# A change to a kernel

A Trainium2 kernel in raw Bass. Each change is traced through the code before it is run; then its result is given, and at the end why.

## The inputs

From the reference program:

~~~python
D_MODEL = 1024
BATCH = 1
SEQ = 512
DEPTH = 2
GRID_W = 64
CTX_LEN = 256
EPS = 1e-6
F32 = jnp.float32
HEAD_DIM = 64
GROUP_W = D_MODEL // 2
D_FF = 256 * ((8 * D_MODEL // 3 + 255) // 256)
N_MOD = 9
NA_HEADS = GROUP_W // HEAD_DIM
NA_WIN_R = 8
NA_WIN_C = 16
NA_QBLK = 16
NA_STRIP = NA_QBLK + NA_WIN_C
SSD_HEADS = GROUP_W // HEAD_DIM
SSD_P = HEAD_DIM
SSD_GROUPS = 2
SSD_STATE = 128
SSD_CONV = 4
SSD_CHUNK = 128
SSD_CONV_CH = GROUP_W + 2 * SSD_GROUPS * SSD_STATE
LRU_W = GROUP_W
LRU_BLOCKS = LRU_W // HEAD_DIM
LRU_BS = LRU_W // LRU_BLOCKS
LRU_CONV = 4
LRU_C = 8.0
DIFF_HEADS = GROUP_W // (2 * HEAD_DIM)
DIFF_QBLK = 128
ROPE_BASE = 10000.0
AB_SPLITS = (GROUP_W, GROUP_W, GROUP_W, GROUP_W, SSD_CONV_CH, 2 * SSD_HEADS)
AB_IN = sum(AB_SPLITS)
CD_SPLITS = (LRU_W, LRU_W, GROUP_W, GROUP_W, GROUP_W)
CD_IN = sum(CD_SPLITS)
kernel_name = 'hybrid_na_ssd_rglru_diffattn_prefix_dit'
~~~

The reference program's inputs, by name, type and shape:

~~~text
x: float32 [1, 512, 1024]
c: float32 [1, 1024]
ctx: float32 [1, 256, 1024]
c_ctx: float32 [1024]
w_mod: float32 [2, 1024, 9216]
b_mod: float32 [2, 9216]
norm_g: float32 [2, 3, 1024]
ffn_w1: float32 [2, 2, 1024, 2816]
ffn_w3: float32 [2, 2, 1024, 2816]
ffn_w2: float32 [2, 2, 2816, 1024]
ab_w_in: float32 [1, 1024, 3088]
ab_w_out: float32 [1, 1024, 1024]
na_q_g: float32 [1, 64]
na_k_g: float32 [1, 64]
na_rpb: float32 [1, 8, 15, 31]
ssd_conv_w: float32 [1, 4, 1024]
ssd_conv_b: float32 [1, 1024]
ssd_dt_bias: float32 [1, 2, 8]
ssd_a_log: float32 [1, 2, 8]
ssd_d: float32 [1, 8]
ssd_norm_g: float32 [1, 512]
cd_w_in: float32 [1, 1024, 2560]
cd_w_out: float32 [1, 1024, 1024]
lru_conv_w: float32 [1, 4, 512]
lru_conv_b: float32 [1, 512]
lru_wa: float32 [1, 2, 8, 64, 64]
lru_ba: float32 [1, 2, 512]
lru_wx: float32 [1, 2, 8, 64, 64]
lru_bx: float32 [1, 2, 512]
lru_lambda: float32 [1, 2, 512]
diff_q_g: float32 [1, 64]
diff_k_g: float32 [1, 64]
diff_lambda: float32 [1, 4, 64]
diff_subln_g: float32 [1, 128]
~~~

## The kernel

This version passes the check below. Parts that the changes do not touch are left out, as marked.

~~~python
from contextlib import ExitStack
import numpy as np
import concourse.bass as bass
import concourse.mybir as mybir
from concourse.alu_op_type import AluOpType as ALU
F32 = mybir.dt.float32
F32R = mybir.dt.float32r
ACT = mybir.ActivationFunctionType
AX = mybir.AxisListType
P = 128
D = 1024
NLAT, NCTX = 512, 256
# ... lines 13 to 58 left out
def build(nc, dr, upto=99):
    ctx = ExitStack()
    with ctx:
# ... lines 62 to 135 left out
        SET = (TB, SQ)
        sL = [[at(f"sL{s}{d}", [P, 512], SET[s] + 512 * d) for d in range(2)] for s in range(2)]
        sE = [[at(f"sE{s}{d}", [P, 512], SET[s] + 1024 + 512 * d) for d in range(2)] for s in range(2)]
# ... lines 139 to 177 left out
        G = [ctx.enter_context(nc.psum_tensor(f"G{s}", [P, 1024], F32)) for s in range(2)]
# ... lines 179 to 181 left out
        def sem(name):
            return ctx.enter_context(nc.semaphore(name))
# ... lines 184 to 225 left out
        r_mm, d_ready, l_ready, e_ready, m_ready, xdt_ready, y_mm, y_read, gz_done = (
            sem(n) for n in ("r_mm", "d_ready", "l_ready", "e_ready", "m_ready", "xdt_ready", "y_mm", "y_read", "gz_done"))
# ... lines 228 to 335 left out
        def _(pe):
# ... lines 337 to 340 left out
            def gemm_step(slot, k, nk, rh, rl, segs):
                W, L = wh[slot][:, k * P:(k + 1) * P], wl[slot][:, k * P:(k + 1) * P]
                for a, b, _s in segs:
                    pe.matmul(G[slot][:, a:b], W, rh[:, k, a:b], start=(k == 0), stop=False)
                for a, b, _s in segs:
                    pe.matmul(G[slot][:, a:b], W, rl[:, k, a:b], start=False, stop=False)
                for a, b, _s in segs:
                    mm = pe.matmul(G[slot][:, a:b], L, rh[:, k, a:b], start=False, stop=(k == nk - 1))
# ... lines 349 to 421 left out
            def na_pe():
# ... lines 423 to 436 left out
                def scores(u):
                    h, bank = u % 8, G[0][:, 512 * (u % 2):512 * (u % 2) + 512]
# ... lines 439 to 455 left out
                def turn(u):
# ... lines 457 to 459 left out
                    for c in range(4):
                        mm = pe.transpose(G[1][:, 512 * (u % 2) + P * c:512 * (u % 2) + P * c + P],
# ... lines 462 to 468 left out
                        pe.wait_ge(o_read, u - 1)
                    for c in range(4):
                        if u < 32:
                            g, w_, first, last = (2 * (u // 8) + c if c < 2 else 6 + c), 0, c == 0, c == 3
                        else:
                            g, w_, first, last = 8 + c % 2, c // 2, c % 2 == 0, c % 2 == 1
                        mm = pe.matmul(o[:, 64 * w_:64 * w_ + 64], nsT[u % 2][:, P * c:P * c + P],
                                       vtile(g)[:, 64 * h:64 * h + 64], start=first, stop=last)
                    mm.then_inc(pv_done, 1)
                def turn_out(gi):
                    pe.wait_ge(o_read, min(8 * gi + 8, NU))
                    if gi >= 2:
                        pe.wait_ge(na_cat, gi - 1)
                    else:
                        pe.wait_ge(vs_ready, 10)
                    for c in range(4):
                        mm = pe.transpose((B6, B7)[gi % 2][:, P * c:P * c + P], onorm[gi % 2][:, P * c:P * c + P],
                                          cst("ident"))
                    mm.then_inc(ot_done, 1)
                pe.wait_ge(kq_done, 8)
                for it in range(NU + 4):
                    if it < NU:
                        scores(it)
                    if it < 4:
                        pe.wait_ge(vs_ready, 10)
                        for _q in range(2):
                            pe.matmul(B7[:, 0:384], cst("ident"), con[:, 0:384], start=True, stop=True)
                    if 0 <= it - 2 < NU:
                        turn(it - 2)
                    if 0 <= it - 3 < NU:
                        values(it - 3)
                    if it >= 12 and (it - 12) % 8 == 0 and (it - 12) // 8 < 4:
                        turn_out((it - 12) // 8)
                turn_out(4)
                turn_out(5)
            def ssd_pe():
                pe.wait_ge(cv_ready, 8)
                for q in range(9):
                    if q < 2:
                        pe.wait_ge(na_cat, 5 + q)
                    else:
                        pe.wait_ge(tk_ready, q - 1)
                    for c in range(4):
                        tt = q if q < 6 else 2 * (q - 6) + c // 2
                        src = cv[:, c if q < 6 else 4 + c % 2, P * tt:P * tt + P]
                        mm = pe.transpose((B6, B7)[q % 2][:, P * c:P * c + P], src, cst("ident"))
                    mm.then_inc(tk_done, 1)
                pe.wait_ge(dt_set, 1)
                pe.wait_ge(o_read, NU)
                aout = NP[:, 0:96].rearrange("p (t c) -> p t c", c=16)
                pe.matmul(aout[:, :, 0:8], cst("trif"), dA[:, :, 0:8], start=True, stop=True)
                pe.matmul(aout[:, :, 8:16], cst("trib"), dA[:, :, 8:16], start=True, stop=True)
                pe.matmul(NP[:, 512:608], cst("ones"), dA[:].rearrange("p t c -> p (t c)"), start=True, stop=True
                          ).then_inc(acs_mm, 1)
                pe.wait_ge(tk_ready, 9)
                pe.wait_ge(pt_ready, NU)
                for s in range(5):
                    for d in range(2):
                        e = 2 * s + d
                        tt = (FWD_SEQ, BWD_SEQ)[d][s]
                        pe.wait_ge(xw_ready, e + 1)
                        if s:
                            pe.wait_ge(h_set, e - 1)
                        for g in range(2):
                            mm = pe.matmul(G[1][:, 512 * d + 256 * g:512 * d + 256 * g + 256],
                                           bst[:, tt, P * g:P * g + P], xw[e % 2][:, 256 * g:256 * g + 256],
                                           start=True, stop=True)
                        mm.then_inc(st_mm, 1)
                def prep_y(u):
                    tt, g, st = u // 2, u % 2, u % 2
                    if u < 2:
                        if u == 0:
                            pe.wait_ge(tk_ready, 9)
                            pe.wait_ge(p_ready, NU)
                        else:
# ... lines 544 to 549 stand in the diff
                    for d in range(2):
                        for hh_ in range(4):
                            col = 8 * d + 4 * g + hh_
                            mm = pe.matmul(G[st][:, 512 * d + P * hh_:512 * d + P * hh_ + P],
                                           dA[:, tt, col:col + 1].to_broadcast([P, P]), cst(("trif", "trib")[d]),
                                           start=True, stop=True)
                    mm.then_inc(r_mm, 1)
                def y(u):
                    tt, g, st = u // 2, u % 2, u % 2
                    pe.wait_ge(m_ready, 2 * (u + 1))
                    pe.wait_ge(xdt_ready, 4 * (u + 1))
                    if u == 0:
                        pe.wait_ge(tm_set, 1)
                        pe.wait_ge(dend_set, 2)
                        pe.wait_ge(h_set, 10)
                    if g == 0 and tt >= 2:
                        pe.wait_ge(y_read, tt - 1)
                    for hh_ in range(4):
                        h = 4 * g + hh_
                        o = NP[64 * (h % 2):64 * (h % 2) + 64, 512 * (tt % 2) + P * (h // 2):512 * (tt % 2) + P * (h // 2) + P]
                        terms = [(xdt[st][d][:, 64 * hh_:64 * hh_ + 64], sL[st][d]) for d in range(2)]
                        for d in range(2):
                            pos = (FWD_SEQ, BWD_SEQ)[d].index(tt)
                            if pos:
                                terms.append((hst[d][pos - 1][:, 64 * h:64 * h + 64], sE[st][d]))
                        for q, (lh, rh_) in enumerate(terms):
                            mm = pe.matmul(o, lh, rh_[:, P * hh_:P * hh_ + P], start=(q == 0), stop=(q == len(terms) - 1))
                    mm.then_inc(y_mm, 1)
                prep_y(0)
                for u in range(12):
                    if u + 1 < 12:
                        prep_y(u + 1)
                    y(u)
                pe.wait_ge(y_read, 6)
                for c in range(4):
                    pe.wait_ge(gsq_done, c + 1)
                    for a, e, _s in SEGS:
                        mm = pe.matmul(NP[:, a:e], cst("ones"), sqg[c % 2][:, a:e], start=(c == 0), stop=(c == 3))
                    mm.then_inc(gn_sum, 1)
            def ab_out_pe():
                def ready(k):
                    if k == 0:
                        pe.wait_ge(na_cat, 6)
# ... lines 593 to 598 stand in the diff
            def ab_pe():
                norm(1, SEGS)
                ab_in_pe()
                na_pe()
                ssd_pe()
                ab_out_pe()
            def cd_in_pe():
                for c in range(CD_IN_T):
                    if c == 0:
                        gemm_pair(CD, xh, xl, SEGS, lambda k: pe.wait_ge(xn_ready, 32 + k + 1))
                    if c >= 2:
                        gemm(CD + c, c % 2, (CD + c) // 2, KC, xh, xl, LSEG if 8 <= c < 12 or c >= 16 else SEGS)
                    if 4 <= c < 7:
                        for tt in (2 * c - 8, 2 * c - 7):
                            if tt >= 2:
                                pe.wait_ge(v2_ready, tt - 1)
                            if tt == 0:
                                for s in range(2):
                                    pe.wait_ge(psum_free[s], (CD + 4) // 2)
                            for q in range(4):
                                mm = pe.transpose((B6, B7)[tt % 2][:, P * q:P * q + P], vT2[:, q, P * tt:P * tt + P],
                                                  cst("ident"))
                            mm.then_inc(v2_done, 1)
                    i = c - 5
                    if 0 <= i < 8:
                        pe.wait_ge(kq_sq, 8 + i + 1)
                        pe.wait_ge(kq_ln, 8 + i)
                        for a, e, _s in (SEGS if i < 4 else LSEG):
                            mm = pe.matmul(NP[:, a:e], cst("blk"), sq[i % 2][:, a:e], start=True, stop=True)
                        mm.then_inc(kq_sum, 1)
                    i = c - 7
                    if 0 <= i < 8:
                        pe.wait_ge(kq_done, 8 + i + 1)
                        if i < 2:
                            pe.wait_ge(v2_ready, 6)
                        else:
                            pe.wait_ge(t2_set, i - 1)
                        src = k2[:, i, 0:NLAT] if i < 4 else q2[:, i - 4, :]
                        pe.matmul((B6, B7)[i % 2], cst("swap"), src, start=True, stop=True).then_inc(rope_mm, 1)
            def cd_mid_pe():
                for s in range(2):
                    pe.wait_ge(psum_free[s], CDO // 2)
                pe.wait_ge(lruw_landed, 16)
                pe.wait_ge(rope_done, 8)
                def gates(p_):
                    if p_:
                        pe.wait_ge(p2_ready, 8 * p_)
                    else:
                        pe.wait_ge(cv_ready, 12)
                    for d in range(2):
                        for g in range(2):
                            if d:
                                pe.wait_ge(gate_sig, 4 * p_ + 1 + g)
                            for a, e, _s in SEGS:
                                mm = pe.matmul(G[g][:, a:e], lruw[:, 8 * g + 4 * d + p_, :], xc[:, p_, a:e],
                                               start=True, stop=True)
                            mm.then_inc(gate_mm, 1)
                def scores(a):
                    qt, h = a // 4, a % 4
                    for s in range(2):
                        if a % 4 == 0:
                            pe.wait_ge(gate_sig, 4 * (a // 4) + 3 + s)
                        else:
                            pe.wait_ge(p2_ready, 2 * a + s - 1)
                        hp = slice(64 * s, 64 * s + 64)
                        for b_, e, _s in SEGS:
                            mm = pe.matmul(G[s][:, b_:e], q2[hp, h, P * qt:P * qt + P], k2[hp, h, b_:e], start=True, stop=True)
                        mm.then_inc(s2_done, 1)
                def turn(a):
                    pe.wait_ge(w_done, a + 1)
                    if a:
                        pe.wait_ge(wt_ready, a)
                    for k in range(NT):
                        mm = pe.transpose(NP[:, P * k:P * k + P], wb[a % 2][:, P * k:P * k + P], cst("ident"))
# ... lines 673 to 713 left out
            for j in PE_MINI:
# ... lines 715 to 718 left out
                for k in range(KC):
                    mm = pe.matmul(G[0][:, 2 * j:2 * j + 2], mini[j][:, k * P:(k + 1) * P], sc[:, k, :],
# ... lines 721 to 740 left out
        def _(act):
# ... lines 742 to 762 left out
            def up(b, hb, look, mods, ns):
                def pair(i, nk, mods=None, more=False):
# ... lines 765 to 768 left out
                    act.activation(g1s[:, 0:ns], G[0][:, 0:ns], ACT.Silu).then_inc(psum_free[0], 1)
# ... lines 770 to 802 left out
            def norm(n, ns):
# ... lines 804 to 807 left out
                act.activation(rstd[:, 0:ns], sq[0][:, 0:ns], ACT.Exp, scale=-0.5).then_inc(rstd_ready, 1)
# ... lines 809 to 819 left out
            def ab_in_act():
                def rs(i):
# ... lines 822 to 828 left out
                    act.activation(rstd[:], ssq[:], ACT.Exp, scale=-0.5).then_inc(kq_rs, 1)
                def silu_conv(i):
                    act.wait_ge(conv_done, i + 1)
                    for a, e, o in ((0, NLAT, 0), (NLAT, T, 3)):
                        ins = act.activation(cv[:, i, a:e], cb[i % 2][:, a + o:e + o], ACT.Silu,
                                             bias=pr("scb")[:, i:i + 1])
                    ins.then_inc(cv_ready, 1)
                for c in range(AB_IN_T):
                    t, s = AB + c, c % 2
                    split_hi(t + 2, s, (t + 2) // 2, KC)
                    if c == 3:
                        act.wait_ge(wdt_landed, 16)
                        act.activation(wdh[:], wdt[:], ACT.Copy).then_inc(wdt_hi, 1)
                        act.activation(ea[:, 0, :], pr("alog"), ACT.Exp).then_inc(dt_exp, 1)
                    if 4 <= c < 12:
                        i = c - 4
                        act.wait_ge(psum_free[s], t // 2 + 1)
                        if i >= 2:
                            act.wait_ge(kq_sum, i - 1)
                        act.activation(sq[i % 2][:], kq[:, i, :], ACT.Square).then_inc(kq_sq, 1)
                        if i:
                            rs(i - 1)
                    if c == 12:
                        rs(7)
                        act.wait_ge(pad_zero, 1)
                    if 12 <= c < 20:
                        i = c - 12
                        act.wait_ge(mm_done, t + 1)
                        if i >= 2:
                            act.wait_ge(conv_done, i - 1)
                        act.activation(pad[i % 2][:, 2:2 + NLAT], G[s][:, 0:NLAT], ACT.Copy)
                        act.activation(pad[i % 2][:, 517:517 + NCTX], G[s][:, NLAT:T], ACT.Copy).then_inc(psum_free[s], 1)
                        if i:
                            silu_conv(i - 1)
                    if c == 14:
                        act.wait_ge(dt_abs, 1)
                        act.activation(dte[:], dtu[:], ACT.Exp, scale=-1.0).then_inc(dt_exp, 1)
                    if c == 20:
                        silu_conv(7)
                    if c >= 20:
                        act.wait_ge(mm_done, t + 1)
                        act.activation(zs[:, c - 20, :], G[s][:, 0:T], ACT.Silu).then_inc(psum_free[s], 1)
            def na_act():
                for g in range(10):
                    act.wait_ge(vt_done, g + 1)
                    act.activation(vtile(g), (B6, B7)[g % 2], ACT.Copy).then_inc(vs_ready, 1)
                def expo(u):
                    act.wait_ge(nmax_ready, u + 1)
                    if u >= 2:
                        act.wait_ge(tr_done, u - 1)
                    st = nst[:, u % 4, :]
                    if u < 32:
                        act.activation(nsP[u % 2][:], nsS[u % 2][:], ACT.Exp, bias=st[:, 0:1], accum_out=st[:, 2:3]
                                       ).then_inc(p_ready, 1)
                    else:
                        for w_ in range(2):
                            r = slice(256 * w_, 256 * w_ + 256)
                            ins = act.activation(nsP[u % 2][:, r], G[0][:, 512 * (u % 2) + 256 * w_:512 * (u % 2) + 256 * w_ + 256],
                                                 ACT.Exp, bias=st[:, w_:w_ + 1], accum_out=st[:, 2 + w_:3 + w_])
                        ins.then_inc(p_ready, 1)
                def copy_pt(u):
                    act.wait_ge(tr_done, u + 1)
                    if u >= 2:
                        act.wait_ge(pv_done, u - 1)
                    act.activation(nsT[u % 2][:], G[1][:, 512 * (u % 2):512 * (u % 2) + 512], ACT.Copy).then_inc(pt_ready, 1)
                def out_hi(gi):
                    act.wait_ge(ot_done, gi + 1)
                    src = (B6, B7)[gi % 2].rearrange("p (c t) -> p c t", c=4)
                    act.activation(cat_view(xh, gi), src if gi >= 4 else src.rearrange("p c (r w) -> p c r w", w=16),
                                   ACT.Copy).then_inc(cat_hi, 1)
                for it in range(NU + 4):
                    if it < NU:
                        expo(it)
                    if 0 <= it - 2 < NU:
                        copy_pt(it - 2)
                    if it >= 13 and (it - 13) % 8 == 0 and (it - 13) // 8 < 4:
                        out_hi((it - 13) // 8)
                out_hi(4)
                out_hi(5)
            def ssd_act():
                for q in range(9):
                    act.wait_ge(tk_done, q + 1)
                    dst = xst[:, q, :] if q < 6 else bst[:, 2 * (q - 6):2 * (q - 6) + 2, :].rearrange("p t c -> p (t c)")
                    act.activation(dst, (B6, B7)[q % 2], ACT.Copy).then_inc(tk_ready, 1)
                act.wait_ge(tm_set, 1)
                act.activation(dend[:], tm[:], ACT.Exp).then_inc(dend_set, 1)
# ... lines 915 to 928 stand in the diff
                    if c >= 2:
                        act.wait_ge(gn_sum, c - 1)
                    act.activation(sqg[c % 2][:], gy[:, c, :], ACT.Square).then_inc(gsq_done, 1)
                act.wait_ge(gn_sum, 4)
                act.activation(lng[:], NP[:, 0:T], ACT.Ln, bias=eps[:, 0:1], scale=1.0 / 512).then_inc(gn_ln, 1)
                act.wait_ge(gn_ln, 1)
                act.activation(rsg[:], lng[:], ACT.Exp, scale=-0.5).then_inc(gn_rs, 1)
                for c in range(4):
                    act.wait_ge(vg_ready, c + 1)
                    act.activation(xh[:, 4 + c, :], vg[c % 2][:], ACT.Copy).then_inc(gcat_hi, 1)
            def cd_in_act():
                def rs(i):
                    ns = T if i < 4 else NLAT
                    act.wait_ge(kq_sum, 8 + i + 1)
                    act.wait_ge(kq_rs, 8 + i)
                    act.activation(ssq[:, 0:ns], NP[:, 0:ns], ACT.Ln, bias=eps[:, 0:1], scale=1.0 / HD).then_inc(kq_ln, 1)
                    act.wait_ge(kq_ln, 8 + i + 1)
                    act.wait_ge(kq_done, 8 + i)
                    act.activation(rstd[:, 0:ns], ssq[:, 0:ns], ACT.Exp, scale=-0.5).then_inc(kq_rs, 1)
                def add_bias(i):
                    act.wait_ge(conv_done, 8 + i + 1)
                    for a, e, o in ((0, NLAT, 0), (NLAT, T, 3)):
                        ins = act.activation(xc[:, i, a:e], cb[i % 2][:, a + o:e + o], ACT.Identity,
                                             bias=pr("lcb")[:, i:i + 1])
                    ins.then_inc(cv_ready, 1)
                for c in range(CD_IN_T):
                    t, s = CD + c, c % 2
                    split_hi(t + 2, s, (t + 2) // 2, KC)
                    if c == 2:
                        act.wait_ge(dl_set, 1)
                        act.activation(coef[:, 1, :], coef[:, 0, :], ACT.Exp, scale=-1.0).then_inc(coef_exp, 1)
                        act.wait_ge(dl_set, 3)
                        act.activation(dl[:, 2:4], dl[:, 0:2], ACT.Exp).then_inc(dl_exp, 1)
                    if 4 <= c < 7:
                        for tt in (2 * c - 8, 2 * c - 7):
                            act.wait_ge(v2_done, tt + 1)
                            act.activation(vtok[:, tt, :], (B6, B7)[tt % 2], ACT.Copy).then_inc(v2_ready, 1)
                    if 4 <= c < 12:
                        i = c - 4
                        act.wait_ge(psum_free[s], t // 2 + 1)
                        if i >= 2:
                            act.wait_ge(kq_sum, 8 + i - 1)
                        if i < 4:
                            act.activation(sq[i % 2][:], k2[:, i, :], ACT.Square).then_inc(kq_sq, 1)
                        else:
                            act.activation(sq[i % 2][:, 0:NLAT], q2[:, i - 4, :], ACT.Square).then_inc(kq_sq, 1)
                        if i:
                            rs(i - 1)
                    if c == 12:
                        rs(7)
                        act.wait_ge(pad_zero, 2)
                    if 12 <= c < 16:
                        i = c - 12
                        act.wait_ge(mm_done, t + 1)
                        if i >= 2:
                            act.wait_ge(conv_done, 8 + i - 1)
                        act.activation(pad[i % 2][:, 2:2 + NLAT], G[s][:, 0:NLAT], ACT.Copy)
                        act.activation(pad[i % 2][:, 517:517 + NCTX], G[s][:, NLAT:T], ACT.Copy).then_inc(psum_free[s], 1)
                        if i:
                            add_bias(i - 1)
                    if c == 16:
                        add_bias(3)
                    if c >= 16:
                        act.wait_ge(mm_done, t + 1)
                        act.activation(gate[:, c - 16, :], G[s][:, 0:NLAT], ACT.Gelu_apprx_tanh).then_inc(psum_free[s], 1)
            def cd_mid_act():
                act.wait_ge(coef_set, 1)
                def gates(p_):
                    for d in range(2):
                        for g, (dst, bias) in enumerate(((lR, "lba"), (lI, "lbx"))):
                            act.wait_ge(gate_mm, 4 * p_ + 2 * d + g + 1)
                            if p_:
                                act.wait_ge(lru_h, p_)
                            act.activation(dst[d][:], G[g][:, 0:T], ACT.Sigmoid, bias=pr(bias)[:, 4 * d + p_:4 * d + p_ + 1]
                                           ).then_inc(gate_sig, 1)
                def decay(p_):
                    for d in range(2):
                        e = 4 * d + p_
                        act.wait_ge(gate_sig, 4 * p_ + 2 * d + 1)
                        act.activation(lA[d][:], lR[d][:], ACT.Exp, scale=coef[:, 6, e:e + 1]).then_inc(lru_a, 1)
# ... lines 1009 to 1017 left out
                def att(a):
                    if a < NA2:
                        for s in range(2):
# ... lines 1021 to 1023 left out
                            act.activation(pb[a % 2][s][:], G[s][:, 0:T], ACT.Exp, bias=st2[:, a % 4, s:s + 1],
# ... lines 1025 to 1051 left out
                act.activation(hrs[:], hsq[:, 1, :], ACT.Exp, scale=-0.5).then_inc(rr_ready, 1)
# ... lines 1053 to 1091 left out
        def _(dve):
            chained = [0]
            def chain(ins):
                chained[0] += 1
                ins.then_inc(dve_chain, 1)
# ... lines 1097 to 1118 left out
            def up(b, hb, look, mods, ns):
                def pair(i, nk):
# ... lines 1121 to 1127 left out
                    dve.tensor_tensor(hf[:, 0:ns], g1s[:, 0:ns], G[1][:, 0:ns], ALU.mult).then_inc(psum_free[1], 1)
# ... lines 1129 to 1141 left out
            def down(d, look, same, n, segs):
                for i in range(DOWN // 2):
                    for s in range(2):
                        t = d + 2 * i + s
                        dve.wait_ge(mm_done, t + 1)
                        for a, b, c in segs:
                            j = 2 * i + s
                            ins = dve.scalar_tensor_tensor(x[:, j, a:b], G[s][:, a:b], modG[:, n, j, c:c + 1],
                                                           x[:, j, a:b], ALU.mult, ALU.add)
                        ins.then_inc(psum_free[s], 1)
# ... lines 1152 to 1184 left out
            def norm(n, segs):
# ... lines 1186 to 1193 left out
                for j in range(KC):
# ... lines 1195 to 1198 left out
                    for a, b, c in segs:
                        ins = dve.tensor_scalar(yn[j % 2][:, a:b], vn[j % 2][:, a:b], modA[:, n, j, c:c + 1],
                                                M[:, c0 + j, c:c + 1], ALU.mult, ALU.add)
                    ins.then_inc(aff_done, 1)
# ... lines 1203 to 1219 left out
            def ab_in_dve():
# ... lines 1221 to 1227 left out
                def conv(i):
# ... lines 1229 to 1233 left out
                    for k in range(4):
                        tap = pr("scw")[:, 4 * i + k:4 * i + k + 1]
                        if k == 0:
                            ins = dve.tensor_scalar(dst[:], src[:, 0:771], tap, None, ALU.mult)
                        else:
                            ins = dve.scalar_tensor_tensor(dst[:], src[:, k:k + 771], tap, dst[:], ALU.mult, ALU.add)
                        if k < 3:
                            ins.then_inc(conv_tap, 1)
                            dve.wait_ge(conv_tap, 3 * i + k + 1)
                    ins.then_inc(conv_done, 1)
                for c in range(AB_IN_T):
                    t, s = AB + c, c % 2
                    if c < 12:
                        dve.wait_ge(mm_done, t + 1)
                        dst = vT[:, c, :] if c < 4 else kq[:, c - 4, :]
                        if c < 8:
                            dve.tensor_copy(dst, G[s][:, 0:T]).then_inc(psum_free[s], 1)
                        else:
                            dve.tensor_copy(dst[:, 0:NLAT].rearrange("p (n r c) -> p n r c", n=4, c=16),
                                            G[s][:, 0:NLAT].rearrange("p (r n c) -> p n r c", n=4, c=16))
                            dve.tensor_copy(dst[:, NLAT:T], G[s][:, NLAT:T]).then_inc(psum_free[s], 1)
# ... lines 1255 to 1258 left out
                    if c == 4:
                        dve.wait_ge(qg_set, 2)
                        for s_ in range(2):
                            ins = dve.memset(pad[s_][:], 0.0)
                        ins.then_inc(pad_zero, 1)
# ... lines 1264 to 1283 left out
            def na_dve():
# ... lines 1285 to 1294 left out
                def biased_max(u):
                    dve.wait_ge(s_done, u + 1)
                    st, bank = nst[:, u % 4, :], G[0][:, 512 * (u % 2):512 * (u % 2) + 512]
                    if u == 0:
                        dve.wait_ge(vs_ready, 10)
                    if u < 32:
# ... lines 1301 to 1305 left out
                        dve.tensor_reduce(st[:, 0:1], nsS[u % 2][:], AX.X, ALU.max, negate=True).then_inc(nmax_ready, 1)
                    else:
                        dve.tensor_reduce(st[:, 0:2], bank.rearrange("p (w k) -> p w k", w=2), AX.X, ALU.max, negate=True
                                          ).then_inc(nmax_ready, 1)
                def scale_out(u):
                    h, st = u % 8, nst[:, u % 4, :]
                    nw = 1 if u < 32 else 2
                    dve.wait_ge(p_ready, u + 1)
                    dve.reciprocal(st[:, 4:4 + nw], st[:, 2:2 + nw]).then_inc(inv_ready, 1)
# ... lines 1315 to 1318 left out
                    for w_ in range(nw):
                        o = NP[:, 512 * (u % 2) + 64 * w_:512 * (u % 2) + 64 * w_ + 64]
                        ins = dve.tensor_scalar(onorm[(u // 8 + w_) % 2][:, 64 * h:64 * h + 64], o, st[:, 4 + w_:5 + w_], None,
                                                ALU.mult)
                    ins.then_inc(o_read, 1)
                def out_lo(gi):
                    dve.wait_ge(cat_hi, gi + 1)
                    src = (B6, B7)[gi % 2].rearrange("p (c t) -> p c t", c=4)
                    if gi < 4:
                        for c in range(4):
                            ins = dve.tensor_tensor(cat_view(xl, gi)[:, c], src[:, c].rearrange("p (r w) -> p r w", w=16),
                                                    cat_view(xh, gi)[:, c].bitcast(F32), ALU.subtract)
                    else:
                        ins = dve.tensor_tensor(cat_view(xl, gi), src, cat_view(xh, gi).bitcast(F32), ALU.subtract)
                    ins.then_inc(na_cat, 1)
# ... lines 1334 to 1342 left out
            def ssd_dve():
# ... lines 1344 to 1350 left out
                for s in range(5):
                    for d in range(2):
# ... lines 1353 to 1363 left out
                        bank = G[1][:, 512 * d:512 * d + 512]
# ... lines 1365 to 1368 left out
                def decays(u):
                    tt, g, st = u // 2, u % 2, u % 2
                    dve.wait_ge(r_mm, u + 1)
                    if u >= 2:
                        dve.wait_ge(y_mm, u - 1)
                    for d in range(2):
                        dve.tensor_tensor(cbm[st][d][:], (B6, B7)[st][:, 0:P], cst(("trif", "trib")[d]), ALU.mult
                                          ).then_inc(cb_set, 1)
                    for d in range(2):
                        for hh_ in range(4):
                            col = 8 * d + 4 * g + hh_
                            r = slice(P * hh_, P * hh_ + P)
                            dve.tensor_scalar(sL[st][d][:, r], G[st][:, 512 * d + P * hh_:512 * d + P * hh_ + P],
                                              acs[:, tt, col:col + 1], 0.0, ALU.subtract, ALU.min).then_inc(d_ready, 1)
                def weights(u):
                    tt, g, st = u // 2, u % 2, u % 2
                    v3 = lambda ap: ap.rearrange("p (h i) -> p h i", h=4)
                    dve.wait_ge(cb_set, 2 * (u + 1))
                    for d in range(2):
                        dve.wait_ge(l_ready, 2 * u + d + 1)
                        dve.tensor_tensor(v3(sL[st][d][:]), v3(sL[st][d][:]),
                                          cbm[st][d][:].unsqueeze(1).to_broadcast([P, 4, P]), ALU.mult).then_inc(m_ready, 1)
                def read_y(tt):
                    dve.wait_ge(y_mm, 2 * tt + 2)
                    for c in range(4):
                        ins = dve.scalar_tensor_tensor(gy[:, c, P * tt:P * tt + P], cv[:, c, P * tt:P * tt + P],
# ... lines 1395 to 1397 left out
                    ins.then_inc(y_read, 1)
# ... lines 1399 to 1416 left out
            def cd_in_dve():
# ... lines 1418 to 1441 left out
                def conv(i):
# ... lines 1443 to 1447 left out
                    for k in range(4):
                        tap = pr("lcw")[:, 4 * i + k:4 * i + k + 1]
                        if k == 0:
                            ins = dve.tensor_scalar(dst[:], src[:, 0:771], tap, None, ALU.mult)
                        else:
                            ins = dve.scalar_tensor_tensor(dst[:], src[:, k:k + 771], tap, dst[:], ALU.mult, ALU.add)
                        if k < 3:
                            ins.then_inc(conv_tap, 1)
                            dve.wait_ge(conv_tap, 24 + 3 * i + k + 1)
                    ins.then_inc(conv_done, 1)
                for c in range(CD_IN_T):
                    t, s = CD + c, c % 2
                    if c < 12:
                        dve.wait_ge(mm_done, t + 1)
                        if c < 8:
                            dve.tensor_copy(vT2[:, c, :] if c < 4 else k2[:, c - 4, :], G[s][:, 0:T]).then_inc(psum_free[s], 1)
                        else:
                            dve.tensor_copy(q2[:, c - 8, :], G[s][:, 0:NLAT]).then_inc(psum_free[s], 1)
# ... lines 1466 to 1476 left out
                    if c == 4:
                        for s_ in range(2):
                            ins = dve.memset(pad[s_][:], 0.0)
                        ins.then_inc(pad_zero, 1)
# ... lines 1481 to 1486 left out
            def cd_mid_dve():
# ... lines 1488 to 1519 left out
                def att(a):
# ... lines 1521 to 1525 left out
                    if a < NA2:
                        for s in range(2):
                            dve.wait_ge(s2_done, 2 * a + s + 1)
                            dve.tensor_reduce(st2[:, a % 4, s:s + 1], G[s][:, 0:T], AX.X, ALU.max, negate=True
                                              ).then_inc(max2_ready, 1)
                    if 1 <= a <= NA2:
                        b = a - 1
                        st = st2[:, b % 4, :]
# ... lines 1534 to 1536 left out
                        dve.reciprocal(st[:, 4:6], st[:, 2:4]).then_inc(inv_ready, 1)
                        dve.wait_ge(inv_ready, NU + 2 * b + 1)
                        dve.scalar_tensor_tensor(st[:, 6:7], st[:, 5:6], dl[:, 5:6], st[:, 2:3], ALU.mult, ALU.mult
# ... lines 1540 to 1543 left out
                        dve.scalar_tensor_tensor(wb[b % 2][:], pb[b % 2][1][:], st[:, 6:7], pb[b % 2][0][:], ALU.mult, ALU.add
# ... lines 1545 to 1586 left out
            pairs = G[0][:, 0:4 * KC].rearrange("p (t s) -> p t s", s=2)
# ... lines 1588 to 1601 left out
                down(ABO, KC if upto >= 2 else 0, KC, 1, SEGS)
            if upto >= 2:
                prep(2, 20)
                norm(2, SEGS)
                ffn(1, 2, BASE["ffn1"], KC, 20, SEGS)
                prep(3, 40)
                norm(3, SEGS)
                ffn(2, 3, BASE["ffn2"], KC if upto >= 3 else 0, None, SEGS)
            if upto >= 3:
                prep(4, 40)
                norm(4, SEGS)
                cd_in_dve()
                cd_mid_dve()
                down(CDO, KC, KC, 4, LSEG)
                prep(5, 40)
                norm(5, LSEG)
                ffn(3, 5, BASE["ffn3"], 0, None, LSEG)
        @block.gpsimd
        def _(pool):
            def add_squares(n, ns):
                for j in range(KC - 1):
                    pool.wait_ge(sq_done, 8 * n + j + 1)
                    if j == 0:
                        pool.tensor_copy(ssq[:, 0:ns], sq[0][:, 0:ns]).then_inc(ssq_acc, 1)
                    else:
                        pool.wait_ge(ssq_acc, 7 * n + j)
                        pool.tensor_tensor(ssq[:, 0:ns], ssq[:, 0:ns], sq[j % 2][:, 0:ns], ALU.add
                                           ).then_inc(ssq_acc, 1)
            def norm(n, ns):
                add_squares(n, ns)
                pool.wait_ge(rstd_ready, n + 1)
                for j in range(1, KC):
                    if j >= 2:
                        pool.wait_ge(aff_done, 8 * n + j - 1)
                    pool.tensor_tensor(vn[j % 2][:, 0:ns], x[:, j, 0:ns], rstd[:, 0:ns], ALU.mult
                                       ).then_inc(v_ready, 1)
            def prod_mods(it0):
                with pool.Fori(0, FH - 1) as i:
                    for j in range(3):
                        pool.wait_ge(mod_dot, i * 3 + (3 * it0 + j + 1))
                        pool.tensor_tensor(mraw[:, j, :], mraw[:, j, :], scb[:, 1, :], ALU.mult).then_inc(mod_prod, 1)
            def ab_pool():
                pool.wait_ge(rb_landed, 16 * ROWS)
                pool.wait_ge(mask_landed, 16)
                pool.wait_ge(bm_zero, 2)
                for u in range(32):
                    n, h = u // 8, u % 8
                    if u >= 2:
                        pool.wait_ge(na_biased, u - 1)
                    row = rb[:, h, 16 - STRIP_OFF[n]:48 - STRIP_OFF[n]]
                    win = bass.AP(tensor=row.tensor, offset=row.offset, ap=[row.ap[0], [RPB_ROW, ROWS], [1, 32]])
                    pool.tensor_tensor(bm[u % 2][:, 0:256].rearrange("p (r c) -> p r c", c=32), win,
                                       namask[:, (0, 1, 1, 2)[n], :].rearrange("p (r c) -> p r c", c=32), ALU.add
                                       ).then_inc(bm_ready, 1)
                pool.wait_ge(dw_set, 1)
                pool.wait_ge(tk_ready, 9)
                for e in range(10):
                    d, tt = e % 2, (FWD_SEQ, BWD_SEQ)[e % 2][e // 2]
                    if e >= 2:
                        pool.wait_ge(st_mm, e - 1)
                    pool.tensor_tensor(xw[e % 2][:].rearrange("p (h q) -> p h q", q=64),
                                       xst[:, tt, :].rearrange("p (h q) -> p h q", q=64),
                                       heads(dend[:, tt, 8 * d:8 * d + 8], 8, 64), ALU.mult).then_inc(xw_ready, 1)
                def gate(tt):
                    pool.wait_ge(y_read, tt + 1)
                    tk = slice(P * tt, P * tt + P)
                    pool.tensor_tensor(gy[:, :, tk], gy[:, :, tk], zs[:, :, tk], ALU.mult).then_inc(gz_done, 1)
                for u in range(12):
                    tt, g, st = u // 2, u % 2, u % 2
                    if u == 0:
                        pool.wait_ge(na_cat, 6)
                    if u >= 2:
                        pool.wait_ge(y_mm, u - 1)
                    for d in range(2):
                        pool.tensor_tensor(xdt[st][d][:].rearrange("p (h q) -> p h q", q=64),
                                           xst[:, tt, 256 * g:256 * g + 256].rearrange("p (h q) -> p h q", q=64),
                                           heads(dt[:, tt, 8 * d + 4 * g:8 * d + 4 * g + 4], 4, 64), ALU.mult
                                           ).then_inc(xdt_ready, 1)
                    pool.wait_ge(e_ready, u + 1)
                    for d in range(2):
                        v = sE[st][d][:].rearrange("p (h i) -> p h i", h=4)
                        pool.tensor_tensor(v, v, cv[:, 6 + g, P * tt:P * tt + P].unsqueeze(1).to_broadcast([P, 4, P]), ALU.mult
                                           ).then_inc(xdt_ready, 1)
                    if g == 1 and tt >= 1:
                        gate(tt - 1)
                gate(5)
            def cd_pool():
                pool.wait_ge(rope_landed, 16)
                for i in range(8):
                    pool.wait_ge(kq_done, 8 + i + 1)
                    pool.wait_ge(dl_set, 3)
                    if i >= 2:
                        pool.wait_ge(rope_done, i - 1)
                    src = k2[:, i, 0:NLAT] if i < 4 else q2[:, i - 4, :]
                    pool.tensor_tensor(t1b[i % 2][:], src, rope[:, 0, :], ALU.mult).then_inc(t1_ready, 1)
                for p_ in range(4):
                    for d in range(2):
                        pool.wait_ge(gate_sig, 4 * p_ + 2 * d + 2)
                        pool.tensor_tensor(lI[d][:], lI[d][:], xc[:, p_, :], ALU.mult).then_inc(lru_ix, 1)
                    for d in range(2):
                        pool.wait_ge(lru_a, 2 * p_ + d + 1)
                        pool.tensor_tensor(lX[d][:], lA[d][:], lA[d][:], ALU.mult).then_inc(lru_a2, 1)
                    for d in range(2):
                        pool.wait_ge(lru_q, 2 * p_ + d + 1)
                        pool.wait_ge(lru_ix, 2 * p_ + d + 1)
                        pool.tensor_tensor(lI[d][:], lI[d][:], lR[d][:], ALU.mult).then_inc(lru_b, 1)
            norm(0, T)
            prod_mods(0)
            prod_mods(10)
            if upto >= 1:
                norm(1, T)
                ab_pool()
            if upto >= 2:
                norm(2, T)
                prod_mods(20)
                prod_mods(30)
                norm(3, T)
            if upto >= 3:
                norm(4, T)
                cd_pool()
                norm(5, NLAT)
def host_arrays(a):
    f = np.float32
    def tiles(w_, cols=None):
        k, n = w_.shape
        return np.ascontiguousarray(w_.reshape(k // P, P, n // P, P).transpose(2, 1, 0, 3)).reshape(n // P, P, k)
    def vec(v):
        return np.asarray(v).reshape(-1, P).T
    out = {}
    xt = np.concatenate([a["x"][0], a["ctx"][0]], axis=0).T
    out["x"] = np.ascontiguousarray(xt.reshape(KC, P, T).transpose(1, 0, 2))
    out["wmn"] = np.stack([a["w_mod"][i].T.reshape(NMT, P, D) for i in range(2)]).reshape(2 * NMT, P, D)
    out["wmk"] = tiles(a["w_mod"][0][:, 0:16 * P])[list(PE_MINI)]
    out["ccb"] = np.broadcast_to(np.stack([a["c"][0], a["c_ctx"]])[None], (P, 2, D))
    w13, w2 = [], []
    for i in range(2):
        for h in range(2):
            t1, t3 = tiles(a["ffn_w1"][i, h]), tiles(a["ffn_w3"][i, h])
            w13.append(np.stack([t1, t3], 1).reshape(2 * FC, P, D))
            for q in range(2):
                w2.append(tiles(a["ffn_w2"][i, h][q * FH * P:(q + 1) * FH * P]))
    out["w13"], out["w2"] = np.concatenate(w13), np.concatenate(w2)
    abw, gw = a["ab_w_in"][0], 512
    order = [(2 * gw, 3 * gw), (gw, 2 * gw), (0, gw), (4 * gw, 6 * gw), (3 * gw, 4 * gw)]
    out["abin"] = np.concatenate([tiles(abw[:, p:q]) for p, q in order])
    out["wdt"] = np.ascontiguousarray(abw[:, 6 * gw:].reshape(KC, P, 16).transpose(1, 0, 2)).reshape(P, KC * 16)
    out["about"] = tiles(a["ab_w_out"][0])
    cdw = a["cd_w_in"][0]
    order = [(4 * gw, 5 * gw), (3 * gw, 4 * gw), (2 * gw, 3 * gw), (gw, 2 * gw), (0, gw)]
    out["cdin"] = np.concatenate([tiles(cdw[:, p:q]) for p, q in order])
    out["cdout"] = tiles(a["cd_w_out"][0])
    bd = np.zeros((2, 2, 4, P, P), f)
    for g, n in enumerate(("lru_wa", "lru_wx")):
        for b in range(2):
            bd[g, :, :, 64 * b:64 * b + 64, 64 * b:64 * b + 64] = a[n][0].reshape(2, 4, 2, 64, 64)[:, :, b]
    out["lruw"] = np.ascontiguousarray(bd.reshape(16, P, P).transpose(1, 0, 2)).reshape(P, 16 * P)
    table = np.zeros(RPB_LEN + 16, f)
# ... lines 1759 to 1811 left out
~~~

## The check

Each version is built for the chip and then run in the instruction-level simulator with its race detector on. The run must end, and the outputs must be finite and agree with the reference within bounds. A version can fail by a data race, a semaphore race, a deadlock, NaN or inf, wrong values, a read of memory that it has not written, or a refusal by the build. The simulator fills memory that was never written with NaN and refuses most reads of bytes that still belong to an earlier tile. The race detector takes semaphore waits and drains, with what follows from them, as order. Queue order serves between TensorE's matmuls and transposes, except in the row-tile case below; on another engine it does not order a compute instruction's write after an earlier compute instruction's read, whatever the distance. It also counts as data races, when nothing orders them, two engines on one PSUM bank and 32-partition quadrant, reads included; two matmuls from different row tiles of one tiling mode into one bank and quadrant; and two Pool instructions in which different Q7 cores both read or both write the same 16 partitions, the cores being counted from each operand's start partition. A wait on an engine's compute instruction covers its earlier compute instructions. Most reads of SBUF or PSUM bytes last written under another tensor's name are refused, padding included.

## Change 1, to the kernel above

~~~diff
--- before.py
+++ after.py
@@ -544,6 +544,7 @@
                             pe.wait_ge(h_set, 10)
                     else:
                         pe.wait_ge(e_ready, u - 1)
+                        pe.wait_ge(d_ready, 8 * (u - 1))
                         pe.wait_ge(cb_set, 2 * (u - 1))
                     tk = slice(P * tt, P * tt + P)
                     pe.matmul((B6, B7)[st][:, 0:P], cv[:, 4 + g, tk], cv[:, 6 + g, tk], start=True, stop=True)
@@ -593,6 +594,7 @@
                     if k >= 4:
                         pe.wait_ge(ssd_cat, k - 3)
                 pe.wait_ge(e_ready, 12)
+                pe.wait_ge(d_ready, 96)
                 gemm_pair(ABO, xh, xl, SEGS, ready)
                 for c in range(2, AB_OUT_T):
                     gemm(ABO + c, c % 2, (ABO + c) // 2, KC, xh, xl, SEGS)
@@ -915,14 +917,15 @@
                 act.activation(cdec[:].rearrange("p t c -> p (t c)"), NP[:, 512:608], ACT.Exp).then_inc(dend_set, 1)
                 for u in range(12):
                     st = u % 2
-                    act.wait_ge(d_ready, 8 * (u + 1))
-                    for d in range(2):
-                        act.activation(sL[st][d][:], sL[st][d][:], ACT.Exp).then_inc(l_ready, 1)
+                    act.wait_ge(r_mm, u + 1)
                     if u >= 2:
                         act.wait_ge(y_mm, u - 1)
                     for d in range(2):
                         ins = act.activation(sE[st][d][:], G[st][:, 512 * d:512 * d + 512], ACT.Exp)
                     ins.then_inc(e_ready, 1)
+                    act.wait_ge(d_ready, 8 * (u + 1))
+                    for d in range(2):
+                        act.activation(sL[st][d][:], sL[st][d][:], ACT.Exp).then_inc(l_ready, 1)
                 for c in range(4):
                     if c == 0:
                         act.wait_ge(gz_done, 6)
~~~

### Trace

1. The diff, hunk by hunk.
   - Hunk 1 (`prep_y`, u >= 2): adds a PE wait `d_ready >= 8 * (u - 1)` before matmuls into B6/B7 and `G[st]`.
   - Hunk 2 (`ab_out_pe`): adds a PE wait `d_ready >= 96` before `gemm_pair` reuses G.
   - Hunk 3 (`ssd_act`): ACT now waits `r_mm >= u + 1`, then `y_mm`, exponentiates `G[st]` into `sE[st]`, increments `e_ready`; only afterwards does it wait `d_ready >= 8 * (u + 1)` and exponentiate `sL[st]`.

2. Hunk 1, counts. `decays(u)` increments `d_ready` once per (d, hh_), 2 x 4 = 8 per unit. At u = 2 the wait is 8, all reads of G[0] by unit 0. At u = 7 it is 48, units 0 to 5. At u = 11 it is 80, units 0 to 9. `prep_y(u)` overwrites the slot that unit u-2 used, and 8(u-1) covers units through u-2. The need is new: `e_ready` u-1 used to imply `d_ready`, since ACT waited for it first. The count fits.

3. Hunk 2, counts. 12 units x 8 = 96, the final value, so the wait is reachable and covers the last DVE reads of G. It closes.

4. Could the new order deadlock? PE issues prep 0, prep 1, y 0, prep 2, y 1, and so on.
   - Unit 0: ACT needs `r_mm` 1, which prep 0 supplies, then `d_ready` 8, which DVE supplies after `r_mm` 1.
   - Unit 2: ACT needs `r_mm` 3 from prep 2, which needs `e_ready` 1 and `d_ready` 8, both from unit 0. `y_mm` 1 comes from y 0, which needs unit 0's `m_ready` and `xdt_ready`.
   - Unit 11: `r_mm` 12, `y_mm` 10 from y 9, then `d_ready` 96. Every dependency points to an earlier unit or an earlier step.
   No cycle shows in the printed lines.

5. Writes of sE and sL. For u >= 2, `act.wait_ge(y_mm, u - 1)` covers y(u-2), the last reader of `sE[st]`; Pool's multiply of that buffer precedes y through `xdt_ready` 4(u+1). The in-place exponential of `sL` still follows `d_ready` 8(u+1), and `weights` still waits on `l_ready`. These are ordered from u = 2 on. For u = 0 and 1 the first sE write lost the `d_ready` wait in front of it; the earlier users of TB and SQ lie partly in left-out lines, so that question stays open.

6. Who else reads G[st] in that window? G[s] is [P, 1024] fp32, 4096 bytes per partition, two 2 KiB banks; d selects the bank. DVE in `decays(u)` runs `dve.tensor_scalar(sL[st][d][:, r], G[st][:, 512 * d + P * hh_ ...]`, preceded by `dve.wait_ge(r_mm, u + 1)` and, for u >= 2, `y_mm` u-1. ACT now reads `G[st][:, 512 * d:512 * d + 512]` after the same two waits. For u = 0 both are released by `r_mm` = 1: ACT reads columns 0:512 of G[0] while DVE reads 0:128, 128:256 and so on of the same bank, on all 128 partitions, so on all four quadrants.

7. Does something else order the pair? ACT before DVE would need DVE to await `e_ready` u+1 or something following it: Pool's second pair of `xdt_ready`, `y_mm` u+1, or `l_ready` of unit u. The `ssd_dve` driver loop is partly left out, but it is unchanged, and in the old code ACT reached `e_ready` u+1 and `l_ready` 2u+1 only after `d_ready` 8(u+1). A DVE wait of that kind ahead of `decays(u)` would have deadlocked the passing version. DVE before ACT would need ACT to see unit u's `d_ready`; that wait now stands after the sE read. The `r_mm` and `y_mm` signals come from PE, whose added waits reach only unit u-2. In between stands DVE's `cbm` work on B6/B7, which delays DVE but is no semaphore. The pair is unordered at u = 0, at u = 5 (G[1], `r_mm` 6, `y_mm` 4) and at u = 11 (G[1], `r_mm` 12, `y_mm` 10).

8. Is read against read a fault? The Trainium skill's PSUM page says ScalarE and VectorE on one bank and quadrant at once collide, reads against reads included, and that the hardware does not arbitrate. The check names the same condition as a data race.

9. Weighing. The added PE counts are right and no deadlock shows. The removed order of `d_ready` ahead of ACT's read of `G[st]` leaves ACT and DVE unordered on both banks of every unit, starting with the first. That holds on any schedule under an order-based detector. The forecast is a data race in the form of a PSUM bank conflict, at unit 0 on G[0].

Verdict before the run: it fails with a data race (chance of passing: 3 in 100).

### Result

The version failed with a data race.

~~~text
PsumBankConflict: PSUM bank conflict (core 0): Activation READ(G0) and the earlier DVE READ(G0) both use PSUM bank 0, partitions 0-31, and nothing orders them: the earlier instruction is DVE instruction #632 and engine Activation is only synchronized with DVE instructions through #622.
Prior Instruction I-11112 : DVE TensorScalarPtr out=[dt.float32@sL00_131_set+384:[[512, 128], [1, 128]]] in=[dt.float32@G0_set+384:[[1024, 128], [1, 128]], dt.float32@acs_191_set+3:[[96, 128], [1, 1]], 0] op0=AluOpType.subtract reverse0=False op1=AluOpType.min reverse1=False apply_transpose=False is_tensor_scalar_addr=False is_scalar_tensor_tensor=False is_tensor_tensor_scan=False negate_second_output=False  update:S[d_ready]++1
Current Instruction I-8526 : ACT Activation wait:S[r_mm]>=1 out=[dt.float32@sE00_135_set:[[512, 128], [1, 512]]] in=[dt.float32@G0_set:[[1024, 128], [1, 512]], 0, 1, 0] func=ActivationFunctionType.Exp 
~~~

## Trying a fix

Steps 6 and 7 found this fault. DVE #632 reads G0 from column 384, `decays(0)` with d 0 and `hh_` 3; Activation, released by `r_mm` 1, knows DVE through #622. Every unit needs order; a DVE wait for `e_ready` keeps ACT's early `sE`.

~~~diff
--- before.py
+++ after.py
@@ -1378,4 +1378,5 @@
                         dve.tensor_tensor(cbm[st][d][:], (B6, B7)[st][:, 0:P], cst(("trif", "trib")[d]), ALU.mult
                                           ).then_inc(cb_set, 1)
+                    dve.wait_ge(e_ready, u + 1)
                     for d in range(2):
                         for hh_ in range(4):
~~~

`e_ready` u+1 follows ACT's reads of both banks of `G[st]`, so DVE's eight reads come after them in every unit. ACT needs only `r_mm` u+1, `y_mm` u-1 and `d_ready` 8u beforehand, all free of `decays(u)`, so no cycle appears. The remaining risk is step 5's open question: the first `sE` write may meet an earlier DVE user of that memory in left-out lines. A pass is likely. Chance of passing: 86 in 100.

The patched version passed the check.

The pass bears out the missing order, and the patch cures it: all eight DVE reads of a unit now follow both ACT reads. It gives up the overlap on `G[st]`, though `cbm` still runs beside ACT. The patched version was not run on a chip. "ACT needs only" in the forecast is too narrow: unit 0 also stands behind `act.wait_ge(tm_set, 1)`. The added PE waits had no run alone.

## Why change 1 failed

The check counts two engines on one PSUM bank and quadrant as a data race when nothing orders them, reads included. The Trainium skill's PSUM page agrees: VectorE and ScalarE reads of one bank and quadrant at the same time raise `PSUM_COLLISION` and mostly return wrong data. Before the change, `act.wait_ge(d_ready, 8 * (u + 1))` ahead of both activations kept them apart. A chip would show this fault where the reads overlap in time; that was not run.

The trace in hindsight. Steps 6 and 7 decided it. One claim beside the forecast is false: step 2's "The need is new". PE runs y(u-2) before `prep_y(u)`, and y(u-2) waits on `m_ready` 2(u-1); `weights(u-2)` raises it only after `l_ready`, which ACT raises after `d_ready` 8(u-1). The printed lines thus already ordered unit u-2's DVE reads ahead of `prep_y(u)`, and the added wait is redundant. So is `d_ready` 96 in `ab_out_pe`, since y(11) waits on `m_ready` 24. The counts recompute: 8(u-1) gives 8, 48 and 80 at u = 2, 7 and 11, and 12 x 8 = 96.

Step 7 rested partly on the left-out `ssd_dve` driver loop; "nothing orders them", said of a DVE read that came earlier, settles it at unit 0. Step 5's doubt about the first sE writes over TB and SQ was left open by the message. The patched version still makes each of those writes before its own unit's `d_ready` wait (unit 1's write stands only behind unit 0's `d_ready` 8) and passed, so no race was found there. Step 4's view that no deadlock occurs is borne out too: the patched version only adds a wait, and its run ended.

To carry over. When a wait in front of a PSUM access is moved or removed, check whether that wait also kept two engines apart on the same bank and quadrant, even if both only read.
